# A change to a kernel

A Trainium2 kernel in Tile for eight cores. Each change is traced through the code before it is run; then its result is given, and at the end why.

## The inputs

From the reference program:

~~~python
D_MODEL = 2048
BATCH = 1
SEQ = 256
DEPTH = 2
N_EVEN = (DEPTH + 1) // 2
N_ODD = DEPTH // 2
EPS = 1e-6
DA_WIDTH = D_MODEL // 2
DA_HEADS = 8
DA_HEAD_DIM = DA_WIDTH // DA_HEADS // 2
DA_V_DIM = 2 * DA_HEAD_DIM
ROPE_DIM = DA_HEAD_DIM // 4
ROPE_THETA = 500000.0
Q_BLOCK = 128
RW_WIDTH = D_MODEL // 2
RW_HEAD = 64
RW_HEADS = RW_WIDTH // RW_HEAD
DECAY_LORA = 64
AAA_LORA = 64
GATE_LORA = 32
RW_IN = 3 * RW_WIDTH + DECAY_LORA + AAA_LORA + GATE_LORA
RW_GN_EPS = 64e-5
EVEN_IN = 3 * DA_WIDTH + RW_IN
EVEN_OUT = DA_WIDTH + RW_WIDTH
HG_EXPAND = 128
HG_HEADS = D_MODEL // HG_EXPAND
HG_HEAD_DIM = D_MODEL // HG_HEADS
HG_CHUNK = 64
ODD_IN = 4 * D_MODEL
FFN_HIDDEN = -(-8 * D_MODEL // (3 * 256)) * 256
kernel_name = "hybrid_diffattn_rwkv7_hgrn2_swiglu"
_drawn_inputs = setup_float32
def setup_float32(seed: int = 0) -> dict:
    key = jax.random.key(0)
    ks = iter(list(jax.random.split(key, 32)))
    nrm = lambda shape, scale: jax.random.normal(next(ks), shape, jnp.float32) * scale
    gain = lambda shape: 1.0 + nrm(shape, 0.02)
    D = D_MODEL
    return {
        "x": nrm((BATCH, SEQ, D), 1.0),
        "attn_norm_g": gain((DEPTH, D)),
        "ffn_norm_g": gain((DEPTH, D)),
        "final_norm_g": gain((D,)),
        "even_w_in": nrm((N_EVEN, D, EVEN_IN), D ** -0.5),
        "even_w_out": nrm((N_EVEN, EVEN_OUT, D), EVEN_OUT ** -0.5),
        "da_lambda": nrm((N_EVEN, 4, DA_HEAD_DIM), 0.1),
        "da_subln_g": gain((N_EVEN, DA_V_DIM)),
        "rw_mu": jax.random.uniform(next(ks), (N_EVEN, RW_IN), jnp.float32),
        "rw_w0": jax.random.uniform(next(ks), (N_EVEN, RW_WIDTH), jnp.float32, minval=-6.5, maxval=-1.5),
        "rw_w_up": nrm((N_EVEN, DECAY_LORA, RW_WIDTH), 0.1 * DECAY_LORA ** -0.5),
        "rw_a0": nrm((N_EVEN, RW_WIDTH), 0.1),
        "rw_a_up": nrm((N_EVEN, AAA_LORA, RW_WIDTH), 0.5 * AAA_LORA ** -0.5),
        "rw_g_up": nrm((N_EVEN, GATE_LORA, RW_WIDTH), GATE_LORA ** -0.5),
        "rw_k_k": 0.85 + nrm((N_EVEN, RW_WIDTH), 0.02),
        "rw_k_a": gain((N_EVEN, RW_WIDTH)),
        "rw_r_k": nrm((N_EVEN, RW_HEADS, RW_HEAD), 0.1),
        "rw_ln_w": gain((N_EVEN, RW_WIDTH)),
        "rw_ln_b": nrm((N_EVEN, RW_WIDTH), 0.01),
        "odd_w_in": nrm((N_ODD, D, ODD_IN), D ** -0.5),
        "odd_w_out": nrm((N_ODD, D, D), D ** -0.5),
        "hg_lower_bound": nrm((DEPTH, D), 1.0),
        "hg_norm_g": gain((N_ODD, HG_HEAD_DIM)),
        "ffn_w_gate": nrm((DEPTH, D, FFN_HIDDEN), D ** -0.5),
        "ffn_w_up": nrm((DEPTH, D, FFN_HIDDEN), D ** -0.5),
        "ffn_w_down": nrm((DEPTH, FFN_HIDDEN, D), FFN_HIDDEN ** -0.5),
    }
def setup_float32(seed=0):
    import zlib
    import numpy as np
    out = dict(_drawn_inputs(seed))
    spreads = {}
    factors = {'ffn_norm_g': 2.744,
     'final_norm_g': 2.94,
     'da_subln_g': 3.776,
     'rw_w_up': 8.0,
     'rw_a0': 2.874,
     'rw_k_k': 7.378,
     'rw_k_a': 5.749,
     'rw_ln_w': 6.233,
     'rw_ln_b': 8.0,
     'hg_norm_g': 7.559}
    for name, (base, spread) in spreads.items():
        noise = np.random.default_rng([zlib.crc32(name.encode()), seed]).standard_normal(out[name].shape)
        drawn = base * np.exp(spread * noise) if base else spread * noise
        out[name] = __import__('jax').numpy.asarray(drawn.astype(out[name].dtype))
    for name, factor in factors.items():
        out[name] = (out[name] * factor).astype(out[name].dtype)
    return out
def setup_inputs():
    return {k: jnp.asarray(v).astype(jnp.bfloat16) for k, v in setup_float32(0).items()}
~~~

## The kernel

This version passes the check below. Parts that the changes do not touch are left out, as marked.

~~~python
import math
import numpy as np
import concourse.bass as bass
from concourse import mybir
BF = mybir.dt.bfloat16
F32 = mybir.dt.float32
U8 = mybir.dt.uint8
AF = mybir.ActivationFunctionType
A = mybir.AluOpType
AX = mybir.AxisListType
C8 = ("core_a", "core_b", "hbm")
G8 = [list(range(8))]
D = 2048
S = 256
HID = 704
EPS = 1e-6
GN_EPS = 64e-5
LAM_INIT = 0.8 - 0.6 * math.exp(-0.3 * 0)
DECAY_C = 0.5 * math.exp(-0.5)
def input_shard_spec():
    return {
        "even_w_out": (None, None, C8),
# ... lines 23 to 69 left out
def kernel(tc, ins, outs):
    nc = tc.nc
    out = outs[0]
    V, SC, PE, GP = nc.vector, nc.scalar, nc.tensor, nc.gpsimd
    pid = nc.partition_id()
    from contextlib import ExitStack
    with ExitStack() as st:
# ... lines 77 to 79 left out
        tmp = st.enter_context(tc.sbuf_pool(name="tmp", bufs=2))
        ET = mybir.EngineType
# ... lines 82 to 89 left out
        def T(pool, shape, dt, tag=None, bufs=None):
            uid[0] += 1
            kw = {}
            if tag is not None:
                kw["tag"] = tag
            if bufs is not None:
                kw["bufs"] = bufs
            return pool.tile(shape, dt, name=f"{tag or 't'}_{uid[0]}", **kw)
        def MMP(dt=F32):
            return T(pools[0], [128, 512 if dt == F32 else 1024], dt, "mm")
        def SMP(dt=F32):
            return T(pools[1], [128, 512 if dt == F32 else 1024], dt, "sm")
# ... lines 102 to 160 left out
        def wload(o, i, lim=None, after=None):
            ins_ = nc.sync.dma_start(out=o, in_=i)
            ins_ = ins_.ins
            if lim is not None:
                tc.add_manual_dep(
# ... lines 166 to 168 left out
            if after is not None:
                tc.add_manual_dep(
# ... lines 171 to 174 left out
        def load_even(t, off, n, dyn=True):
            src = win[:, bass.ds(pid * 128 + off, n)] if dyn else win[:, off : off + n]
            wload(t, src.rearrange("(k p) n -> p k n", p=128))
            return t
        xgs = [T(act, [128, 8, 258], BF, f"xg{h}") for h in range(2)]
        xsl = xgs[0][:, 0:2, 0:256]
        def row(i):
            nm = ("rw_w0", "rw_a0", "rw_k_k", "rw_k_a", "rw_r_k", "rw_ln_w", "rw_ln_b")[i]
            src = ins[nm][:, :] if nm != "rw_r_k" else ins[nm][:, :, :].rearrange("a b c -> a (b c)")
            nc.sync.dma_start(out=prB[5 + i : 6 + i, :], in_=src)
# ... lines 185 to 195 left out
        w_qa = load_even(wA[:, 3], 0, 128)
        nc.sync.dma_start(out=cr[:], in_=cr_d[:, :])
        w_ka = load_even(wB[:, 0], 1024, 128)
        w_v = load_even(wA[:, 2], 5120, 128)
        nc.sync.dma_start(out=wup[0:32, 2, :], in_=ins["rw_g_up"][0])
        nc.sync.dma_start(out=prC[0:1, :], in_=ins["da_subln_g"][:, :])
        nc.sync.dma_start(out=prC[3:7, :], in_=ins["ffn_norm_g"][:, :].rearrange("l (m p) -> (l m) p", p=128))
        nc.sync.dma_start(
            out=prC[1:3, :], in_=ins["attn_norm_g"][1, bass.ds(pid * 256, 256)].rearrange("(m p) -> m p", p=128)
        )
        nc.sync.dma_start(out=prC[7:11, :], in_=ins["hg_lower_bound"][:, :].rearrange("l (m p) -> (l m) p", p=128))
        nc.sync.dma_start(out=prC[11:12, :], in_=ins["hg_norm_g"][:, :])
        nc.sync.dma_start(out=lamb[0:1, :], in_=ins["da_lambda"][:, :, :].rearrange("a b c -> a (b c)"))
        w_va = load_even(wB[:, 1], 2048, 128)
        nc.sync.dma_start(out=xsl, in_=x_in[:, bass.ds(pid * 256, 256)].rearrange("(h p) c -> p h c", p=128))
        nc.sync.dma_start(out=gfin[:], in_=ins["final_norm_g"][:].partition_broadcast(128))
        def load_sq(name, ap, lim):
            t = T(wp, [128, 16, 256], BF, name)
            for q in range(4):
                wload(t[:, 4 * q : 4 * q + 4, :], ap[q * 512 : (q + 1) * 512, :].rearrange("(k p) n -> p k n", p=128), lim)
            return t
        def load_gu(layer, lim, hold=()):
            ts = [T(wp, [128, 4, 2, HID], BF, f"wgu{g}") for g in range(4)]
            for q, nm in enumerate(("ffn_w_gate", "ffn_w_up")):
                for g in range(8):
                    if (q, g) in hold:
                        continue
                    wload(
                        ts[g // 2][:, 2 * (g % 2) : 2 * (g % 2) + 2, q, :],
                        ins[nm][layer, g * 256 : (g + 1) * 256, :].rearrange("(k p) n -> p k n", p=128),
                        lim,
                    )
            return ts
        wds = [T(wp, [128, 6, 1024], BF, f"wd{g}") for g in range(2)]
        def load_down(layer, lim, after=None):
            src = ins["ffn_w_down"][layer]
            for g in range(2):
                for q in range(2):
                    cs = slice(g * 1024 + q * 512, g * 1024 + q * 512 + 512)
                    ts_ = slice(q * 512, q * 512 + 512)
                    wload(wds[g][:, 0:3, ts_], src[0:384, cs].rearrange("(k p) n -> p k n", p=128), lim, after)
                    after = None
                    wload(wds[g][:, 3:5, ts_], src[384:640, cs].rearrange("(k p) n -> p k n", p=128), lim)
                    wload(wds[g][0:64, 5, ts_], src[640:704, cs], lim)
            return wds
        w_o0 = load_sq("w_o", ins["even_w_out"][0], 3)
        w_gu0 = load_gu(0, 3, tuple((1, g) for g in range(3, 8)))
        def rsqrt(o, ss, n, scale, eps, floor=None):
            t = T(tmp, [128, 8], F32, "rsq", 4)
            if floor is None:
                V.tensor_scalar(t[:, 0:n], ss, scale, eps, op0=A.mult, op1=A.add)
            else:
                V.tensor_scalar(t[:, 0:n], ss, floor, None, op0=A.max)
            GP.tensor_tensor(o, t[:, 0:n], mh[:, 0:n], op=A.pow)
        def gather(dst, src, stream):
            with tc.collective(replica_groups=G8, shared_outs=[dst[:]], sems=1, stream=stream) as cc:
                (r,) = cc.sems
                i = cc.remote_dma_broadcast_einops(dst[:], src[:], remote_sem=r, repeat="R p f -> S p R f")
                cc.wait_inc(r, i, acquire=[dst[:]])
        def alltoall(dst, src, stream):
            with tc.collective(replica_groups=G8, shared_outs=[dst], sems=1, stream=stream) as cc:
                (r,) = cc.sems
                i = cc.remote_dma_broadcast_einops(dst, src, remote_sem=r, rearrange="R p S f -> S p R f")
                cc.wait_inc(r, i, acquire=[dst])
# ... lines 260 to 270 left out
        for h in range(2):
            for e in range(2):
                V.memset(scs[h][e][:], 0.0)
        hTs = [T(act, [128, 6, 128], BF, f"hid{h}") for h in range(2)]
        for h in range(2):
            V.memset(hTs[h][64:128, 5, :], 0.0)
        for g in range(2):
            V.memset(wds[g][64:128, 5, :], 0.0)
        sqp = [T(psq, [128, 4, 128], F32, f"sq{h}") for h in range(2)]
        ttp = [T(psq, [128, 4, 128], F32, f"tt{h}") for h in range(2)]
        def warm(n, first=False):
            for i in range(n):
                PE.matmul(
                    fl(ttp[0])[:, 256:512], lhsT=zer[:, 0:128], rhs=zer[:], start=(first and i == 0), stop=True,
                    skip_group_check=True,
                )
        def warm2(n):
            ps = MMP()
            for i in range(n):
                PE.matmul(ps[:, 0:256], lhsT=zer[:, 0:128], rhs=zer[:], start=True, stop=True)
# ... lines 291 to 294 left out
        warm(2)
        hT0 = T(act, [128, 16, 256], BF, "hT0")
        mixg = [T(act, [128, 8, 256], BF, f"mixg{h}") for h in range(2)]
        mixes = [T(act, [128, 256], BF, f"mix{h}") for h in range(2)]
        pls = [T(act, [128, 258], BF, f"pl{h}") for h in range(2)]
        def evac0(h, g, pt, on_act):
            ts = slice(h * 128, h * 128 + 128)
            if on_act:
                for k in range(4):
                    kk_ = g * 4 + k
                    SC.activation(hT0[:, kk_, ts], pt[:, k * 128 : (k + 1) * 128], AF.Copy, scale=g0[:, kk_ : kk_ + 1])
            else:
                V.tensor_tensor(
                    hT0[:, g * 4 : g * 4 + 4, ts],
# ... lines 309 to 313 left out
        for h in range(2):
            ss = T(tmp, [128, 2], F32, "mx")
            jk = mixg[h][:].rearrange("p r f -> p (r f)")
            t = T(tmp, [128, 8], F32, "rsq", 4)
            rs = T(tmp, [128, 1], F32, "rs", 4)
            dg = T(tmp, [128, 128], BF, "dgb")
            SC.activation(jk[:, 0:1024], xt[h][:, 0:1024], AF.Square, accum_out=ss[:, 0:1])
            V.tensor_tensor_reduce(
                jk[:, 1024:2048], xt[h][:, 1024:2048], xt[h][:, 1024:2048], 1.0, 0.0, A.mult, A.add, ss[:, 1:2]
            )
            V.tensor_tensor(t[:, 1:2], ss[:, 0:1], ss[:, 1:2], op=A.add)
            V.tensor_scalar(t[:, 0:1], t[:, 1:2], 1.0 / D, EPS, op0=A.mult, op1=A.add)
            GP.tensor_tensor(rs[:], t[:, 0:1], mh[:, 0:1], op=A.pow)
            dgs.append((dg, rs))
            if h == 0:
                V.tensor_scalar(dg[:], identb, rs[:], None, op0=A.mult)
                V.tensor_copy(g0[:], psp[:, 0:16])
        for h in range(2):
            dg = dgs[h][0]
            for g in range(4):
                if h == 0 and g == 2:
                    V.tensor_scalar(dgs[1][0][:], identb, dgs[1][1][:], None, op0=A.mult)
                pt = MMP() if g % 2 else SMP()
                for k in range(4):
                    kk_ = g * 4 + k
# ... lines 339 to 344 left out
        def proj_some(ps, wt, c0, n, ks):
            for k in ks:
                PE.matmul(ps[0:n, 0:256], lhsT=wt[:, k, c0 : c0 + n], rhs=hT0[:, k, :], start=(k == 0), stop=(k == 15))
        def proj(wt, c0, n):
            ps = MMP()
            proj_some(ps, wt, c0, n, range(16))
            return ps
        def shifted(ps, i, n, name, dt=F32):
            o = T(l0, [128, 256], dt, name)
            SC.activation(o[0:n, :], ps[0:n, 0:256], AF.Copy, scale=pd[0:n, i : i + 1])
            V.scalar_tensor_tensor(
                o[0:n, 1:256], ps[0:n, 0:255], MU(i)[0:n], o[0:n, 1:256], op0=A.mult, op1=A.add
            )
            return o
        ps_k = proj(w_k, 0, 128)
        psp = SMP(BF)
# ... lines 361 to 363 left out
        MU = lambda i: pr[:, i : i + 1]
# ... lines 365 to 373 left out
        ksq = T(l0, [128, 256], BF, "ksq")
        SC.activation(ksq[:], kk0[:], AF.Square)
        rk = T(tmp, [128, 4], F32, "rk")
        ps_lo = MMP()
        proj_some(ps_lo, w_lo, 0, 128, range(16))
# ... lines 379 to 401 left out
        tw = T(l0, [128, 256], F32, "tw")
        SC.activation(tw[:], psz[:, 0:256], AF.Tanh, scale=0.5, bias=pd[:, 5:6])
        ta = T(l0, [128, 256], F32, "ta")
        SC.activation(ta[:], psz[:, 256:512], AF.Tanh, scale=0.5, bias=pd[:, 6:7])
        for h in range(2):
            V.tensor_tensor_scan(vs[:, h, 1:129], tw[:, h * 128 : h * 128 + 128], onesf[:], 0.0, op0=A.add, op1=A.add)
        ew = T(l0, [128, 2, 129], F32, "ew")
        SC.activation(ew[:], vs[:], AF.Exp, scale=-DECAY_C)
        iw = T(l0, [128, 2, 128], F32, "iw")
        SC.activation(iw[:], vs[:, :, 1:129], AF.Exp, scale=DECAY_C)
        bn = T(l0, [128, 256], F32, "bn")
        V.tensor_scalar(bn[:], ta[:], -0.5, -0.5, op0=A.mult, op1=A.add)
# ... lines 414 to 433 left out
        def tri_init(h):
            for e in range(2):
                PE.matmul(sqp[h][:, e, :], lhsT=ar[:, h, 0, :], rhs=bp[:, h, e, :], start=True, stop=True)
                PE.matmul(sqp[h][:, 2 + e, :], lhsT=bp[:, h, e, :], rhs=ar[:, h, 0, :], start=True, stop=True)
            V.copy_predicated(fl(ams[h]), maskA, fl(sqp[h]))
            cur[h] = ams[h]
        def tri_start(h):
            tb = T(l0, [128, 2, 128], BF, f"ttb{h}", 2)
            V.tensor_tensor(tb[:], ams[h][:, 2:4, :], identb.unsqueeze(1).broadcast_to([128, 2, 128]), op=A.add)
            tts[h] = tb
            for e in range(2):
                PE.matmul(
                    ttp[h][:, e, :], lhsT=identb, rhs=ams[h][:, 2 + e, :], start=(e == 0), stop=False, skip_group_check=True
                )
                PE.matmul(ttp[h][:, e, :], lhsT=identb, rhs=identb, start=False, stop=True, skip_group_check=True)
        def tri_square(h, last):
            for e in range(2):
                PE.matmul(sqp[h][:, e, :], lhsT=cur[h][:, 2 + e, :], rhs=cur[h][:, e, :], start=True, stop=True)
                if not last:
                    PE.matmul(sqp[h][:, 2 + e, :], lhsT=cur[h][:, e, :], rhs=cur[h][:, 2 + e, :], start=True, stop=True)
            n = 2 if last else 4
            sq = T(l0, [128, 4, 128], BF, f"sqs{h}", 2)
            (SC.copy if h == 0 else V.tensor_copy)(sq[:, 0:n, :], sqp[h][:, 0:n, :])
            cur[h] = sq
        def tri_update(h):
            for e in range(2):
                PE.matmul(
                    ttp[h][:, e, :], lhsT=cur[h][:, e, :], rhs=tts[h][:, e, :], start=False, stop=True, skip_group_check=True
                )
            tb = T(l0, [128, 2, 128], BF, f"ttb{h}", 2)
            (V.tensor_copy if h == 0 else SC.copy)(tb[:], ttp[h][:, 0:2, :])
            tts[h] = tb
        def score(h, e):
            ps = MMP()
            PE.matmul(ps[:, 0:128], lhsT=bp[:, h, e, :], rhs=ar[:, h, 1, :], start=True, stop=True)
            PE.matmul(
                ps[:, 128:384], lhsT=kp[:, h, e, :], rhs=ar[:, h].rearrange("p a t -> p (a t)"), start=True, stop=True
            )
            V.copy_predicated(fl(scs[h][e]), maskS, ps[:, 0:384])
# ... lines 473 to 476 left out
        def rw_x(h, step):
            if step == 0:
                px = T(psq, [128, 512], F32, "sq0")
                for e in range(2):
                    o = px[:, e * 64 : e * 64 + 64]
                    if h:
                        PE.matmul(o, lhsT=ar[:, h, 0, :], rhs=s0bd[:, e, :], start=True, stop=False)
                    PE.matmul(o, lhsT=scs[h][e][:, 1, :], rhs=vt[:, h, e * 64 : e * 64 + 64], start=(h == 0), stop=True)
                rh = T(l0, [128, 128], BF, f"rh{h}")
                SC.copy(rh[:], px[:, 0:128])
                xbs[h] = rh
            else:
                px = T(psq, [128, 512], F32, "tt1")
                for e in range(2):
# ... lines 491 to 497 left out
        def rw_state():
            pS = T(psq, [128, 512], F32, "sq0")
            for e in range(2):
                PE.matmul(pS[:, e * 64 : e * 64 + 64], lhsT=bk[:, e, :], rhs=xbs[0][:, e, :], start=True, stop=False)
                PE.matmul(
                    pS[:, e * 64 : e * 64 + 64], lhsT=bk[:, 2 + e, :], rhs=vt[:, 0, e * 64 : e * 64 + 64],
                    start=False, stop=True,
                )
            V.tensor_scalar(fl(s0bd), pS[:, 0:128], ew[:, 0, 128:129], None, op0=A.mult)
        ybs = [None, None]
        def rw_y(h):
            py = T(psq, [128, 512], F32, ("tt0", "sq1")[h])
            for e in range(2):
                o = py[:, e * 64 : e * 64 + 64]
                if h:
                    PE.matmul(o, lhsT=ar[:, h, 1, :], rhs=s0bd[:, e, :], start=True, stop=False)
                PE.matmul(o, lhsT=scs[h][e][:, 2, :], rhs=vt[:, h, e * 64 : e * 64 + 64], start=(h == 0), stop=False)
                PE.matmul(o, lhsT=scs[h][e][:, 0, :], rhs=xbs[h][:, e, :], start=False, stop=True)
            bs = T(tmp, [128, 2, 6], F32, "bs")
            mv = T(tmp, [128, 2, 2], F32, "mv")
            for e in range(2):
                V.bn_stats(bs[:, e, :], py[:, e * 64 : e * 64 + 64])
                V.bn_aggr(mv[:, e, :], bs[:, e, :])
            rs = T(tmp, [128, 2], F32, "rs2")
            rsqrt(rs[:], mv[:, :, 1], 2, 1.0, GN_EPS)
            ybs[h] = (py, mv, rs)
        def rw_yb(h):
            py, mv, rs = ybs[h]
            yb = T(l0, [128, 128], BF, "yb", 2)
            for e in range(2):
                V.tensor_scalar(
                    yb[:, e * 64 : e * 64 + 64], py[:, e * 64 : e * 64 + 64], mv[:, e, 0:1], rs[:, e : e + 1],
                    op0=A.subtract, op1=A.mult,
                )
            ybs[h] = yb
        def rw_fin(h):
            pt = SMP(BF)
            PE.transpose(pt[:, 0:128], ybs[h][:], identb)
            yt = T(l0, [128, 128], F32, "yt")
            V.scalar_tensor_tensor(yt[:], pt[:, 0:128], pr[:, 10:11], bo[:, h * 128 : h * 128 + 128], op0=A.mult, op1=A.add)
            return V.tensor_tensor(mixes[h][:, 128:256], yt[:], gt[:, h * 128 : h * 128 + 128], op=A.mult)
        def rope_a(ps):
            qb = T(l0, [128, 256], BF, "qb")
            SC.copy(qb[:], ps[:, 0:256])
            tt = T(l0, [128, 2, 256], F32, "pe")
            V.tensor_tensor(tt[:, 1, :], ps[:, 0:256], cosm, op=A.mult)
            return qb, tt
        def rope_b(qt, name, eng=GP):
            qb, tt = qt
            pp = SMP()
            PE.matmul(pp[:, 0:256], lhsT=rotT, rhs=qb[:], start=True, stop=True)
            V.tensor_tensor(tt[:, 0, :], pp[:, 0:256], sinm, op=A.mult)
            o = T(l0, [128, 256], BF, name)
            eng.tensor_tensor(o[:], tt[:, 0, :], tt[:, 1, :], op=A.add)
            return o
        va = T(l0, [128, 2, 128], BF, "va")
        wts = [None, None]
        sms, pes = [None, None], [None, None]
        def att_scores(h, parts=(0, 1)):
            kend = (h + 1) * 128
            if 0 in parts:
                ps = SMP()
                p3 = ps[:].rearrange("p (c k) -> p c k", c=2)
                for c in range(2):
                    PE.matmul(p3[:, c, 0:kend], lhsT=qr[:, h * 128 : h * 128 + 128], rhs=kc[:, c, 0:kend], start=True, stop=False)
                    PE.matmul(p3[:, c, kend - 128 : kend], lhsT=identb, rhs=maddb, start=False, stop=True)
                mx = T(tmp, [128, 2], F32, "mx")
                V.reduce_max(mx[:], p3[:, :, 0:kend], axis=AX.X)
                V.tensor_scalar(mx[:], mx[:], -0.125, None, op0=A.mult)
                sms[h] = (p3, mx)
            if 1 in parts:
                p3, mx = sms[h]
                sm = T(tmp, [128, 2], F32, "smx")
                pe = T(act, [128, 2, 256], F32, f"xt{h}")
                for c in range(2):
                    SC.activation(
                        pe[:, c, 0:kend], p3[:, c, 0:kend], AF.Exp, scale=0.125, bias=mx[:, c : c + 1], accum_out=sm[:, c : c + 1]
                    )
                sms[h], pes[h] = sm, pe
        ees = [None, None]
        def att_norm(h):
            kend = (h + 1) * 128
            sm, pe = sms[h], pes[h]
            rt = T(tmp, [128, 2], F32, "rt")
            V.reciprocal(sm[:, 1:2], sm[:, 1:2])
            V.scalar_tensor_tensor(rt[:, 0:1], sm[:, 0:1], nlam[:], sm[:, 1:2], op0=A.mult, op1=A.mult)
            V.scalar_tensor_tensor(rt[:, 1:2], sm[:, 0:1], EPS, sm[:, 0:1], op0=A.mult, op1=A.mult)
            wb = T(l0, [128, 256], BF, "wb", 2)
            V.scalar_tensor_tensor(wb[:, 0:kend], pe[:, 1, 0:kend], rt[:, 0:1], pe[:, 0, 0:kend], op0=A.mult, op1=A.add)
            wts[h] = wb
            ees[h] = rt
        def att_trans(h):
            kend = (h + 1) * 128
            pt = SMP(BF)
            for b in range(h + 1):
                PE.transpose(pt[:, b * 128 : b * 128 + 128], wts[h][:, b * 128 : b * 128 + 128], identb)
            wt = T(l0, [128, 256], BF, "wt", 2)
            SC.copy(wt[:, 0:kend], pt[:, 0:kend])
            wts[h] = wt
        obs = [None, None]
        def att_out(h):
            po = MMP() if h else SMP()
            for b in range(h + 1):
                PE.matmul(
                    po[:, 0:128], lhsT=wts[h][:, b * 128 : b * 128 + 128], rhs=va[:, b, :], start=(b == 0), stop=(b == h)
                )
            ss = T(tmp, [128, 1], F32, "ss", 4)
            SC.activation(junk[:, 0:128], po[:, 0:128], AF.Square, accum_out=ss[:])
            rs = T(tmp, [128, 1], F32, "rs", 4)
            t = T(tmp, [128, 8], F32, "rsq", 4)
            V.tensor_scalar(t[:, 0:1], ss[:], 1.0 / 128, ees[h][:, 1:2], op0=A.mult, op1=A.add)
            GP.tensor_tensor(rs[:], t[:, 0:1], mh[:, 0:1], op=A.pow)
            obs[h] = (po, rs)
        def att_ob(h):
            po, rs = obs[h]
            ob = T(l0, [128, 128], BF, "ob", 2)
            SC.activation(ob[:], po[:, 0:128], AF.Copy, scale=rs[:])
            obs[h] = ob
        def att_fin(h):
            pt = SMP(BF)
            PE.transpose(pt[:, 0:128], obs[h][:], identb)
            SC.activation(mixes[h][:, 0:128], pt[:, 0:128], AF.Copy, scale=pe2[:, 0:1])
        def lev_a(last=False, first=False):
            for h in range(2):
                tri_square(h, last)
                if first:
                    tri_start(h)
        def lev_b():
            for h in range(2):
                tri_update(h)
# ... lines 628 to 631 left out
        glx = shifted(ps_gl, 4, 32, "rkb")
        SC.activation(glx[0:32, :], glx[0:32, :], AF.Tanh, scale=0.5)
        GP.tensor_scalar(glt[0:32, :], glx[0:32, :], 0.5, 0.5, op0=A.mult, op1=A.add)
        proj_some(ps_q, w_qa, 0, 128, range(8, 16))
# ... lines 636 to 654 left out
        V.tensor_scalar(pe2[:, 0:1], pc[:, 0:1], 1.0 - LAM_INIT, None, op0=A.mult)
        lp = T(tmp, [128, 128], F32, "lp", 1)
        l4 = lamb[:].rearrange("p (a b c) -> p a b c", a=2, b=2)
        V.tensor_tensor(lp[:].rearrange("p (a c) -> p a c", a=2), l4[:, :, 0, :], l4[:, :, 1, :], op=A.mult)
        ld2 = T(tmp, [128, 2], F32, "ld2", 1)
        V.reduce_sum(ld2[:], lp[:].rearrange("p (a c) -> p a c", a=2), axis=AX.X)
        pt = SMP(BF)
        for e in range(2):
# ... lines 663 to 673 left out
        PE.matmul(psl[:, 0:2], lhsT=onesf[:], rhs=ld2[:], start=True, stop=True)
        le = T(tmp, [128, 2], F32, "le", 1)
        SC.activation(le[:], psl[:, 0:2], AF.Exp)
        nlam = T(cst, [128, 1], F32, "nlam")
# ... lines 678 to 682 left out
        proj_some(ps_v, w_v, 0, 128, range(4, 10))
        V.tensor_tensor(nlam[:], le[:, 1:2], le[:, 0:1], op=A.subtract)
        V.tensor_scalar(nlam[:], nlam[:], -LAM_INIT, None, op0=A.add)
        att_scores(0)
        lev_b()
        lev_a(last=True)
        proj_some(ps_v, w_v, 0, 128, range(10, 12))
        att_scores(1, (0,))
# ... lines 691 to 696 left out
        def proj_va(h, ks):
            for k in ks:
                PE.matmul(
                    pva[:, h * 128 : h * 128 + 128], lhsT=hT0[:, k, h * 128 : h * 128 + 128], rhs=w_va[:, k, :],
                    start=(k == 0), stop=(k == 15),
                )
# ... lines 703 to 732 left out
        rw_y(1)
        att_ob(0)
        att_out(1)
        SC.activation(bo[:], bo[:], AF.Identity, bias=pr[:, 11:12])
        att_fin(0)
        warm2(5)
        rw_yb(0)
        rw_fin(0)
        gather(mixg[0], mixes[0], "s0")
        att_ob(1)
        rw_yb(1)
        att_fin(1)
        warm2(2)
        rw_fin(1)
        gather(mixg[1], mixes[1], "s1")
        warm2(10)
        xres = T(act, [128, 2, 2, 128], F32, "xres")
        for h in range(2):
            psp = SMP(BF)
            for m in range(2):
                PE.transpose(psp[:, m * 128 : m * 128 + 128], xsl[:, h, m * 128 : m * 128 + 128], identb)
            V.tensor_copy(xres[:, h].rearrange("p m t -> p (m t)"), psp[:, 0:256])
        lbt = T(cst, [128, 2], F32, "lbt")
        V.tensor_tensor(lbt[:], pc[:, 9:11], pc[:, 7:9], op=A.subtract)
        SC.activation(lbt[:], lbt[:], AF.Tanh, scale=0.5)
        V.tensor_scalar(lbt[:], lbt[:], 0.5, 0.5, op0=A.mult, op1=A.add)
        V.tensor_scalar(pe2[:, 1:3], lbt[:], -0.5, 0.5, op0=A.mult, op1=A.add)
        V.tensor_scalar(pe2[:, 3:5], lbt[:], 0.5, 0.5, op0=A.mult, op1=A.add)
        V.tensor_scalar(pe2[:, 5:7], lbt[:], 0.5, -0.5, op0=A.mult, op1=A.add)
        p0x.close()
        pools[0] = st.enter_context(tc.psum_pool(name="pm1", bufs=5, reuse_waits="tile"))
        pools[1] = st.enter_context(tc.psum_pool(name="ps1", bufs=3, reuse_waits="tile"))
        pas = [T(act, [128, 8, 256], BF, f"xt{h}") for h in range(2)]
        pb_ = T(act, [128, 2, 8, 256], BF, "hT0")
        pbs = [pb_[:, h] for h in range(2)]
        def out_proj(h, wo, order, ps=None, ms=(0, 1)):
            if ps is None:
                ps = MMP()
            for m in ms:
                for i, (kt, r, j) in enumerate(order):
                    PE.matmul(
                        ps[:, m * 128 : m * 128 + 128], lhsT=wo[:, kt, m * 128 : m * 128 + 128],
                        rhs=mixg[h][:, r, j * 128 : j * 128 + 128], start=(i == 0), stop=(i == 15),
                    )
            return ps
        def hilo(pl, ss):
            V.tensor_copy(pl[:, 256:257], ss)
            return V.tensor_tensor(pl[:, 257:258], ss, pl[:, 256:257], op=A.subtract)
        sgs = [T(act, [128, 8, 2], BF, f"sg{h}") for h in range(2)]
        apart = [False, False]
        gates = [None, None]
        def gather_ap(dst, src, stream):
            with tc.collective(replica_groups=G8, shared_outs=[dst], sems=1, stream=stream) as cc:
                (r,) = cc.sems
                i = cc.remote_dma_broadcast_einops(dst, src, remote_sem=r, repeat="R p f -> S p R f")
                cc.wait_inc(r, i, acquire=[dst])
        def bound_a(h, ps, gcol, split=False):
            xr = xres[:, h].rearrange("p m t -> p (m t)")
            V.tensor_tensor(xr, xr, ps[:, 0:256], op=A.add)
            sq = T(tmp, [128, 256], BF, "sqx")
            SC.activation(sq[:], xr, AF.Square)
            pl = pls[h]
            for m in range(2):
                last = V.tensor_scalar(
                    pl[:, m * 128 : m * 128 + 128], xres[:, h, m, :], pc[:, gcol + m : gcol + m + 1], None, op0=A.mult
                )
            gates[h] = last
            apart[h] = split
            if split:
                gather_ap(xgs[h][:, :, 0:256], pl[:, 0:256], f"s{h}")
            return sq
        def bound_b(h, sq):
            pq = SMP()
            for m in range(2):
                PE.matmul(pq[:, 0:1], lhsT=sq[:, m * 128 : m * 128 + 128], rhs=onesb[:], start=(m == 0), stop=(m == 1))
            last = hilo(pls[h], pq[:, 0:1])
            if apart[h]:
                gather_ap(sgs[h][:], pls[h][:, 256:258], f"t{h}")
            else:
                gather(xgs[h], pls[h], f"s{h}")
            return last
        def boundary(h, ps, gcol, split=False):
            return bound_b(h, bound_a(h, ps, gcol, split))
        def token_ss(h):
            ss = T(tmp, [128, 1], F32, "ssg")
            V.reduce_sum(ss[:], sgs[h][:] if apart[h] else xgs[h][:, :, 256:258], axis=AX.XY)
            return ss
        def ffn_up(h, wgu, parts):
            xg = xgs[h]
            if 0 in parts:
                state[h] = [None, T(tmp, [128, HID], BF, "hb"), None]
            if state[h][0] is None and (1 in parts or 2 in parts):
                ss = token_ss(h)
                t = T(tmp, [128, 2], F32, "rsf")
                V.tensor_scalar(t[:, 0:1], ss[:], 4.0 / D, 4.0 * EPS, op0=A.mult, op1=A.add)
                V.tensor_scalar(t[:, 1:2], ss[:], 2.0 / D, 2.0 * EPS, op0=A.mult, op1=A.add)
                rr = T(tmp, [128, 2], F32, f"rr{h}")
                GP.tensor_tensor(rr[:], t[:], mh[:, 3:5], op=A.pow)
                state[h][0] = rr
            rr, hb, pg = state[h]
            def mm(o, q, c0, n):
                for k in range(16):
                    w = wgu[k // 4][:, k % 4, :, c0 : c0 + n] if q is None else wgu[k // 4][:, k % 4, q, c0 : c0 + n]
                    PE.matmul(
                        o, lhsT=xg[:, k // 2, (k % 2) * 128 : (k % 2) * 128 + 128], rhs=w, start=(k == 0), stop=(k == 15)
                    )
            def glu(g, u, c0, n):
                th = T(tmp, [128, 512], F32, "th")
                SC.activation(th[:, 0:n], g, AF.Tanh, scale=rr[:, 0:1])
                V.scalar_tensor_tensor(th[:, 0:n], th[:, 0:n], 1.0, g, op0=A.add, op1=A.mult)
                V.scalar_tensor_tensor(hb[:, c0 : c0 + n], u, rr[:, 1:2], th[:, 0:n], op0=A.mult, op1=A.mult)
            if 0 in parts:
                pg = MMP()
                mm(pg[:], 0, 0, 512)
                state[h][2] = pg
            if 1 in parts:
                pu = MMP()
                mm(pu[:], 1, 0, 512)
                glu(pg[:], pu[:], 0, 512)
            if 2 in parts:
                pr_ = MMP()
                mm(pr_[:, 0:384].rearrange("p (q n) -> p q n", q=2), None, 512, 192)
                glu(pr_[:, 0:192], pr_[:, 192:384], 512, 192)
        state = [None, None]
        def ffn_hid_a(h):
            hb = state[h][1]
            hT = hTs[h]
            pt = SMP(BF)
            for k in range(4):
                PE.transpose(pt[:, k * 128 : k * 128 + 128], hb[:, k * 128 : k * 128 + 128], identb)
            SC.copy(hT[:, 0:2, :], pt[:, 0:256].rearrange("p (k t) -> p k t", k=2))
            V.tensor_copy(hT[:, 2:4, :], pt[:, 256:512].rearrange("p (k t) -> p k t", k=2))
        def ffn_hid_b(h):
            hb = state[h][1]
            hT = hTs[h]
            pt = SMP(BF)
            PE.transpose(pt[:, 0:128], hb[:, 512:640], identb)
            PE.transpose(pt[0:64, 128:256], hb[:, 640:704], identb)
            SC.copy(hT[:, 4, :], pt[:, 0:128])
            V.tensor_copy(hT[0:64, 5, :], pt[0:64, 128:256])
        def ffn_hid(h):
            ffn_hid_a(h)
            ffn_hid_b(h)
        def ffn_down(h, wd, mid=None, hid=True):
# ... lines 877 to 880 left out
            for q in range(4):
# ... lines 882 to 888 left out
                if q % 2 == 0:
                    V.tensor_copy(dst, ps[:])
                else:
                    SC.copy(dst, ps[:])
                if q == 0 and mid is not None:
                    mid()
            alltoall(pbs[h], pa[:], f"s{h}")
        def ffn_sum(h):
            ps = MMP()
            for m in range(2):
                for r in range(8):
                    PE.matmul(
                        ps[:, m * 128 : m * 128 + 128], lhsT=pbs[h][:, r, m * 128 : m * 128 + 128], rhs=identb,
                        start=(r == 0), stop=(r == 7),
                    )
            return ps
        ord0 = [(j * 8 + r, r, j) for r in range(8) for j in range(2)]
        ord1 = [(2 * r + j, r, j) for r in range(8) for j in range(2)]
# ... lines 907 to 918 left out
        def load_odd(t, s_, after=None):
            for q in range(4):
                wload(
                    t[:, 4 * q : 4 * q + 4, :],
                    win1[q * 512 : (q + 1) * 512, bass.ds(pid * 256 + s_ * 2048, 256)].rearrange(
                        "(k p) n -> p k n", p=128
                    ),
                    5 if s_ in (0, 1) else 4,
                    after if q == 0 else None,
                )
        w1f = T(wp, [128, 16, 256], BF, "wC")
# ... lines 930 to 946 left out
        ffn_hid_b(1)
        ffn_down(1, w_d0, lambda: bound_b(0, sq0), False)
        l0x.close()
        l1 = st.enter_context(tc.sbuf_pool(name="l1", bufs=2, reuse_waits="tile"))
# ... lines 951 to 955 left out
        def hg_pj(h, w, ms=(0, 1), ps=None):
            if ps is None:
                ps = MMP()
            for m in ms:
                for k in range(16):
                    PE.matmul(
                        ps[:, m * 128 : m * 128 + 128], lhsT=w[:, k, m * 128 : m * 128 + 128],
                        rhs=xgs[h][:, k // 2, (k % 2) * 128 : (k % 2) * 128 + 128], start=(k == 0), stop=(k == 15),
                    )
            return ps
        def hg_stat(h):
            ss = token_ss(h)
            t = T(tmp, [128, 2], F32, "rsf")
            V.tensor_scalar(t[:, 0:1], ss[:], 1.0 / D, EPS, op0=A.mult, op1=A.add)
            V.tensor_scalar(t[:, 1:2], ss[:], 4.0 / D, 4.0 * EPS, op0=A.mult, op1=A.add)
            rr = T(l1, [128, 2], F32, "hrr")
            GP.tensor_tensor(rr[:], t[:], mh[:, 0:2], op=A.pow)
            dg = T(tmp, [128, 128], F32, "dg")
            V.tensor_scalar(dg[:], identf, rr[:, 0:1], None, op0=A.mult)
            hs[h].update(rr=rr, dg=dg)
        def hg_R(h):
            s = hs[h]
            ps = SMP()
            PE.matmul(ps[:, 0:128], lhsT=onesf[:], rhs=s["dg"][:], start=True, stop=True)
            R = T(l1, [128, 128], F32, "hR")
            SC.copy(R[:], ps[:, 0:128])
            s["R"] = R
        p2 = lambda ps: ps[:, 0:256].rearrange("p (m t) -> p m t", m=2)
        def hg_f(h):
# ... lines 985 to 987 left out
            V.tensor_tensor(th[:], p2(s["pf"]), Rb, op=A.mult)
            SC.activation(th[:], th[:], AF.Tanh, scale=0.5)
            lf = T(l1, [128, 2, 128], F32, "hlf")
            k = T(l1, [128, 2, 128], F32, "hk")
# ... lines 992 to 998 left out
        def hg_qev(h):
            s = hs[h]
            Rb = s["R"][:].unsqueeze(1).broadcast_to([128, 2, 128])
            q = T(l1, [128, 2, 128], F32, "hq")
            V.tensor_tensor(q[:], p2(s["pq"]), Rb, op=A.mult)
            s["q"] = q
        def hg_scan(h):
# ... lines 1006 to 1012 left out
            eq = T(l1, [128, 2, 128], F32, "heq")
            V.tensor_tensor(eq[:].rearrange("p e (j t) -> p e j t", j=4), b4, mid.broadcast_to([128, 2, 4, 32]), op=A.subtract)
            ek = T(l1, [128, 2, 128], BF, "hek")
            SC.activation(ek[:], eq[:], AF.Exp, scale=-1.0)
            ff = T(l1, [128, 2, 5, 4], F32, "hff")
            for e in range(2):
                me = b4[:, e, :, 15]
                V.tensor_tensor(
                    ff[:, e, 0:4, :], me.unsqueeze(2).broadcast_to([128, 4, 4]), me.unsqueeze(1).broadcast_to([128, 4, 4]),
                    op=A.subtract,
                )
                V.tensor_tensor(ff[:, e, 4, :], b[:, e, 127:128].broadcast_to([128, 4]), me, op=A.subtract)
            V.tensor_scalar(ff[:], ff[:], 0.0, None, op0=A.min)
            SC.activation(ff[:], ff[:], AF.Exp)
            SC.activation(eq[:], eq[:], AF.Exp)
            s.update(b=b, eq=eq, ek=ek, ff=ff)
        def hg_exp(h):
# ... lines 1030 to 1048 left out
            if h:
# ... lines 1050 to 1053 left out
                s["qi"] = qi
            else:
                kb = T(l1, [128, 2, 128], BF, "hkb", 1)
                GP.tensor_tensor(
# ... lines 1058 to 1061 left out
        def hg_ig(h, ks):
            s = hs[h]
            xg = xgs[h]
            if 0 in ks:
                s["pig"] = MMP()
            ps = s["pig"]
            for kt in ks:
                PE.matmul(
                    ps[:], lhsT=xg[:, kt // 2, (kt % 2) * 128 : (kt % 2) * 128 + 128], rhs=w1ig[:, kt, :],
                    start=(kt == 0), stop=(kt == 15),
                )
        def hg_one(h, q, ks):
            s = hs[h]
            if 0 in ks:
                s[f"p{q}"] = MMP()[:, 0:256]
            ps = s[f"p{q}"]
            for kt in ks:
                PE.matmul(
                    ps, lhsT=xgs[h][:, kt // 2, (kt % 2) * 128 : (kt % 2) * 128 + 128],
                    rhs=w1ig[:, kt, q * 256 : q * 256 + 256], start=(kt == 0), stop=(kt == 15),
                )
        def hg_iev(h):
            s = hs[h]
            it = T(l1, [128, 256], BF, "hi")
            SC.activation(it[:], s["p0"], AF.Copy, scale=s["rr"][:, 0:1])
            s["it"] = it
        def hg_gev(h):
            s = hs[h]
            gg = T(l1, [128, 256], F32, "hgg")
            SC.activation(gg[:], s["p1"], AF.Tanh, scale=s["rr"][:, 1:2])
            V.scalar_tensor_tensor(gg[:], gg[:], 1.0, s["p1"], op0=A.add, op1=A.mult)
            s["gg"] = gg
        def hg_igev(h):
            s = hs[h]
            s["p0"], s["p1"] = s["pig"][:, 0:256], s["pig"][:, 256:512]
            hg_iev(h)
            hg_gev(h)
# ... lines 1099 to 1111 left out
        def hg_out_a(h):
# ... lines 1113 to 1115 left out
            for e in range(2):
                o = po[:, e * 128 : e * 128 + 128]
                if h:
                    PE.matmul(o, lhsT=s["qi"][:, e, :], rhs=S1[:, e, :], start=True, stop=False)
                PE.matmul(o, lhsT=aTs[h][:, e, :], rhs=it[:, e * 128 : e * 128 + 128], start=(h == 0), stop=True)
            ss = T(l1, [128, 2], F32, "hss")
            for e in range(2):
                SC.activation(junk[:, 0:128], po[:, e * 128 : e * 128 + 128], AF.Square, accum_out=ss[:, e : e + 1])
            r2 = T(l1, [128, 2], F32, "hr2")
            rsqrt(r2[:], ss[:], 2, 1.0 / 128, EPS)
            s.update(po=po, r2=r2)
        def hg_out_b(h):
            s = hs[h]
            po, r2 = s["po"], s["r2"]
            V.tensor_scalar(r2[:], r2[:], s["rr"][:, 1:2], None, op0=A.mult)
            ob = T(l1, [128, 256], BF, "hob")
            for e in range(2):
                es = slice(e * 128, e * 128 + 128)
                V.scalar_tensor_tensor(ob[:, es], po[:, es], r2[:, e : e + 1], s["gg"][:, es], op0=A.mult, op1=A.mult)
            s["ob"] = ob
        def hg_state_a():
            s = hs[0]
            pt = SMP(BF)
            for e in range(2):
                PE.transpose(pt[:, e * 128 : e * 128 + 128], s["kb"][:, e, :], identb)
            kt_ = T(l1, [128, 256], BF, "hkt", 1)
            SC.copy(kt_[:], pt[:, 0:256])
            s["kt"] = kt_
        def hg_state_b():
            s = hs[0]
            pS = SMP()
            for e in range(2):
                PE.matmul(
                    pS[:, e * 128 : e * 128 + 128], lhsT=s["kt"][:, e * 128 : e * 128 + 128],
                    rhs=s["it"][:, e * 128 : e * 128 + 128], start=True, stop=True,
                )
            V.tensor_copy(S1[:].rearrange("p a b -> p (a b)"), pS[:, 0:256])
        def hg_fin(h):
            pt = SMP(BF)
            ob = hs[h]["ob"]
            for e in range(2):
                PE.transpose(pt[:, e * 128 : e * 128 + 128], ob[:, e * 128 : e * 128 + 128], identb)
            if h == 0:
                V.tensor_scalar(mixes[h][:], pt[:, 0:256], pc[:, 11:12], None, op0=A.mult)
            else:
                SC.activation(mixes[h][:], pt[:, 0:256], AF.Copy, scale=pc[:, 11:12])
        hg_stat(0)
        hs[0]["pf"] = hg_pj(0, w1f)
        hg_R(0)
        hg_f(0)
        hs[0]["pq"] = hg_pj(0, w1q)
        hg_qev(0)
        sq1 = bound_a(1, ffn_sum(1), 1, True)
        hg_scan(0)
        hg_ig(0, range(6))
        bound_b(1, sq1)
        hg_exp(0)
        hg_ig(0, range(6, 16))
        hg_stat(1)
        hg_igev(0)
        pf1 = hg_pj(1, w1f, (0,))
        hg_att(0)
        hg_state_a()
        hg_pj(1, w1f, (1,), pf1)
        hg_R(1)
        hs[1]["pf"] = pf1
        hg_out_a(0)
        hg_state_b()
        hg_f(1)
        pq1 = hg_pj(1, w1q)
        hs[1]["pq"] = pq1
        hg_qev(1)
        hg_out_b(0)
        hg_scan(1)
        hg_one(1, 0, range(8))
        hg_fin(0)
        gather(mixg[0], mixes[0], "s0")
        hg_one(1, 0, range(8, 16))
        hg_iev(1)
        hg_exp(1)
        hg_one(1, 1, range(11))
        hg_att(1, (0,))
        hg_one(1, 1, range(11, 13))
        hg_att(1, (1,))
        hg_one(1, 1, range(13, 16))
        hg_out_a(1)
        hg_gev(1)
        po0 = out_proj(0, w_o1, ord1)
        sq0 = bound_a(0, po0, 5, True)
        hg_out_b(1)
        hg_fin(1)
        gather(mixg[1], mixes[1], "s1")
        bound_b(0, sq0)
        warm2(5)
        def final_part(h, m, split):
            n = 128 if split else 256
            c0 = m * 128
            ps = MMP()
            for mm_ in ((m,) if split else (0, 1)):
                PE.matmul(
                    ps[:, mm_ * 128 - c0 : mm_ * 128 - c0 + 128], lhsT=xres[:, h, mm_, :], rhs=identf, start=(mm_ == m),
                    stop=False, skip_group_check=True,
                )
            for r in range(8):
                src = pbm[:, m, r, :] if split else pbs[h][:, r, :]
                PE.matmul(ps[:, 0:n], lhsT=identb, rhs=src, start=False, stop=(r == 7), skip_group_check=True)
            pl = pls[h]
            ss = T(tmp, [128, 1], F32, "ssf")
            sq = T(tmp, [128, 256], BF, "sqx")
            SC.activation(sq[:, 0:n], ps[:, 0:n], AF.Square, accum_out=ss[:])
            V.tensor_tensor(pl[:, c0 : c0 + n], ps[:, 0:n], gfin[:, c0 : c0 + n], op=A.mult)
            return ss
        def final_sum(h):
            ss = final_part(h, 0, False)
            hilo(pls[h], ss[:])
            apart[h] = False
            gather(xgs[h], pls[h], f"s{h}")
        pam = pas[1][:].rearrange("p r c -> p (r c)").rearrange("p (m r c) -> p m r c", m=2, r=8)
        pbm = pbs[1].rearrange("p r c -> p (r c)").rearrange("p (m r c) -> p m r c", m=2, r=8)
        def final_out(h):
            ss = token_ss(h)
            rs = T(tmp, [128, 1], F32, "rso")
            rsqrt(rs[:], ss[:], 1, 1.0 / D, EPS)
            xg = xgs[h]
            oh = out[0, h * 128 : h * 128 + 128, :].rearrange("p (r c) -> p r c", r=8)
            V.tensor_scalar(xg[:, 0:4, 0:256], xg[:, 0:4, 0:256], rs[:], None, op0=A.mult)
            nc.sync.dma_start(out=oh[:, 0:4], in_=xg[:, 0:4, 0:256])
            SC.activation(xg[:, 4:6, 0:256], xg[:, 4:6, 0:256], AF.Copy, scale=rs[:])
            V.tensor_scalar(xg[:, 6:8, 0:256], xg[:, 6:8, 0:256], rs[:], None, op0=A.mult)
            SC.dma_start(out=oh[:, 4:8], in_=xg[:, 4:8, 0:256])
        ffn_up(0, w_gu1, (0,))
        sq1 = bound_a(1, out_proj(1, w_o1, ord1), 5, True)
        ffn_up(0, w_gu1, (1,))
        w_d1 = load_down(1, 2, bound_b(1, sq1))
        ffn_up(1, w_gu1, (0,))
        ffn_up(0, w_gu1, (2,))
        ffn_up(1, w_gu1, (1,))
        ffn_hid(0)
        ffn_up(1, w_gu1, (2,))
        ffn_down(0, w_d1, lambda: ffn_hid(1), False)
        for m in range(2):
            for g in range(2):
                ps = MMP()
                for k in range(6):
                    PE.matmul(
                        ps[:], lhsT=hTs[1][:, k, :], rhs=w_d1[g][:, k, :].rearrange("p (r m c) -> p m r c", m=2, c=128)[:, m],
                        start=(k == 0), stop=(k == 5),
                    )
                dst = pam[:, m, 4 * g : 4 * g + 4, :].rearrange("p r c -> p (r c)")
                if g == 0:
                    V.tensor_copy(dst, ps[:])
                else:
                    SC.copy(dst, ps[:])
            alltoall(pbm[:, m], pam[:, m], ("s1", "t1")[m])
            if m == 0:
                final_sum(0)
        ss0 = final_part(1, 0, True)
        gather_ap(xgs[1][:, :, 0:128], pls[1][:, 0:128], "s1")
        ss1 = final_part(1, 1, True)
        V.tensor_tensor(ss1[:], ss1[:], ss0[:], op=A.add)
        hilo(pls[1], ss1[:])
        apart[1] = False
        gather_ap(xgs[1][:, :, 128:258], pls[1][:, 128:258], "t1")
        final_out(0)
        final_out(1)
~~~

## The check

Each version is built for the chip and then run in the instruction-level simulator with its race detector on. The run must end, and the outputs must be finite and agree with the reference within bounds. A version can fail by a data race, a semaphore race, a deadlock, NaN or inf, wrong values, a read of memory that it has not written, or a refusal by the build. The simulator fills memory that was never written with NaN and refuses most reads of bytes that still belong to an earlier tile. Tile gives a tile its slot at its first write; tiles of one tag take their slots in the order in which the code first writes them, while other ready work may be reordered; a deadlock over slots is found when the kernel is built.

## Change 1, to the kernel above

~~~diff
--- before.py
+++ after.py
@@ -775,9 +775,8 @@
                         rhs=mixg[h][:, r, j * 128 : j * 128 + 128], start=(i == 0), stop=(i == 15),
                     )
             return ps
-        def hilo(pl, ss):
-            V.tensor_copy(pl[:, 256:257], ss)
-            return V.tensor_tensor(pl[:, 257:258], ss, pl[:, 256:257], op=A.subtract)
+        def ssum(h):
+            return pls[h][:, 256:258].bitcast(F32)
         sgs = [T(act, [128, 8, 2], BF, f"sg{h}") for h in range(2)]
         apart = [False, False]
         gates = [None, None]
@@ -805,7 +804,7 @@
             pq = SMP()
             for m in range(2):
                 PE.matmul(pq[:, 0:1], lhsT=sq[:, m * 128 : m * 128 + 128], rhs=onesb[:], start=(m == 0), stop=(m == 1))
-            last = hilo(pls[h], pq[:, 0:1])
+            last = V.tensor_copy(ssum(h), pq[:, 0:1])
             if apart[h]:
                 gather_ap(sgs[h][:], pls[h][:, 256:258], f"t{h}")
             else:
@@ -815,7 +814,7 @@
             return bound_b(h, bound_a(h, ps, gcol, split))
         def token_ss(h):
             ss = T(tmp, [128, 1], F32, "ssg")
-            V.reduce_sum(ss[:], sgs[h][:] if apart[h] else xgs[h][:, :, 256:258], axis=AX.XY)
+            V.reduce_sum(ss[:], (sgs[h][:] if apart[h] else xgs[h][:, :, 256:258]).bitcast(F32), axis=AX.XY)
             return ss
         def ffn_up(h, wgu, parts):
             xg = xgs[h]
@@ -1227,7 +1226,7 @@
             return ss
         def final_sum(h):
             ss = final_part(h, 0, False)
-            hilo(pls[h], ss[:])
+            V.tensor_copy(ssum(h), ss[:])
             apart[h] = False
             gather(xgs[h], pls[h], f"s{h}")
         pam = pas[1][:].rearrange("p r c -> p (r c)").rearrange("p (m r c) -> p m r c", m=2, r=8)
@@ -1238,11 +1237,11 @@
             rsqrt(rs[:], ss[:], 1, 1.0 / D, EPS)
             xg = xgs[h]
             oh = out[0, h * 128 : h * 128 + 128, :].rearrange("p (r c) -> p r c", r=8)
-            V.tensor_scalar(xg[:, 0:4, 0:256], xg[:, 0:4, 0:256], rs[:], None, op0=A.mult)
-            nc.sync.dma_start(out=oh[:, 0:4], in_=xg[:, 0:4, 0:256])
-            SC.activation(xg[:, 4:6, 0:256], xg[:, 4:6, 0:256], AF.Copy, scale=rs[:])
-            V.tensor_scalar(xg[:, 6:8, 0:256], xg[:, 6:8, 0:256], rs[:], None, op0=A.mult)
-            SC.dma_start(out=oh[:, 4:8], in_=xg[:, 4:8, 0:256])
+            V.tensor_scalar(xg[:, 0:2, 0:256], xg[:, 0:2, 0:256], rs[:], None, op0=A.mult)
+            nc.sync.dma_start(out=oh[:, 0:2], in_=xg[:, 0:2, 0:256])
+            SC.activation(xg[:, 2:4, 0:256], xg[:, 2:4, 0:256], AF.Copy, scale=rs[:])
+            V.tensor_scalar(xg[:, 4:8, 0:256], xg[:, 4:8, 0:256], rs[:], None, op0=A.mult)
+            SC.dma_start(out=oh[:, 2:8], in_=xg[:, 2:8, 0:256])
         ffn_up(0, w_gu1, (0,))
         sq1 = bound_a(1, out_proj(1, w_o1, ord1), 5, True)
         ffn_up(0, w_gu1, (1,))
@@ -1272,8 +1271,7 @@
         ss0 = final_part(1, 0, True)
         gather_ap(xgs[1][:, :, 0:128], pls[1][:, 0:128], "s1")
         ss1 = final_part(1, 1, True)
-        V.tensor_tensor(ss1[:], ss1[:], ss0[:], op=A.add)
-        hilo(pls[1], ss1[:])
+        V.tensor_tensor(ssum(1), ss1[:], ss0[:], op=A.add)
         apart[1] = False
         gather_ap(xgs[1][:, :, 128:258], pls[1][:, 128:258], "t1")
         final_out(0)
~~~

### Trace

1. The diff, in order.
- Hunk 1: `hilo`, two VectorE writes into bf16 columns 256 and 257 of `pls[h]`, goes. `ssum(h)` arrives, an fp32 view of the same two columns.
- Hunk 2: in `bound_b`, one `V.tensor_copy(ssum(h), pq[:, 0:1])` replaces the two operations. It reads PSUM tag "sm".
- Hunk 3: `token_ss` reduces an fp32 view of `sgs[h]` or of `xgs[h][:, :, 256:258]`.
- Hunk 4: `final_sum` copies `ss` into `ssum(h)`.
- Hunk 5: `final_out` splits its eight r blocks 2/2/4 over VectorE, ScalarE and VectorE instead of 4/2/2. The output DMAs carry 0:2 and 2:8.
- Hunk 6: the final half-1 addition writes `ssum(1)` directly.
No tag, pool, semaphore or gather call changes.

2. Geometry of the `pls` view. `pls` is `T(act, [128, 258], BF, ...)`, so a row is 516 bytes. Columns 256:258 occupy bytes 512 to 515, which is one fp32 word at word 128 of the row. The Trainium skill's SBUF page requires an operand to start at a multiple of its element size. Byte 512 is a multiple of 4, and pool padding keeps the tile base aligned. The shape becomes [128, 1].

3. Geometry of the gathered views. `xgs[h]` is [128, 8, 258] bf16. Block r puts its word at byte 516r + 512: 512 for r = 0, 2576 for r = 4, 4124 for r = 7. Each is a multiple of 4. The outer step of 258 bf16 is 129 fp32, a whole number, so [128, 8, 1] with step 129 is expressible. The last word ends at 4128, the row's end. For `sgs[h]`, [128, 8, 2], the word for r lies at 4r, giving [128, 8, 1] with step 1. Could an odd row length have left a half-word step? 258 is even, so no.

4. Do the writers and readers agree on the encoding everywhere? Formerly the reader added sixteen bf16 numbers, hi and lo per core; now it adds eight fp32 words. Any surviving hi/lo writer would then be misread. The printed callers of `hilo` were `bound_b`, `final_sum` and the final half-1 tail, and all three are replaced. The only printed reader is `token_ss`, used by `ffn_up`, `hg_stat` and `final_out`. Lines 907 to 918 and 930 to 946 are left out, so a further direct use there cannot be seen. The printed set is consistent.

5. Split phase, first trip. `bound_a(..., True)` sends `pl[:, 0:256]` on stream s and sets `apart[h]`. `bound_b` writes the word at bytes 512 to 515, then `gather_ap(sgs[h][:], pls[h][:, 256:258], f"t{h}")` sends two bf16 columns. Source and destination are both bf16, so no cast takes place and the four bytes travel intact. Each receiver's `sgs[h][:, r, :]` gets core r's word. The wait carries `acquire=[dst]`, so the reduction reads after arrival.

6. Unsplit phase. `gather(xgs[h], pls[h], ...)` moves all 258 columns and block r receives bytes 516r to 516r+515. With `apart[h]` false, the read at 516r + 512 hits the word. For the final half 1, `gather_ap(xgs[1][:, :, 128:258], pls[1][:, 128:258], "t1")` carries 130 columns. These include the word, and `apart[1] = False` precedes `final_out(1)`. All eight words are written before they are read.

7. Does an fp32 write followed by a bf16 DMA read lose the dependency? Both name the same tile and the same bytes 512 to 515, and the tile history orders RAW and WAR. The old code had a second VectorE operation reading column 256 after the first wrote it. With one operation left, that same-engine dependency disappears. The earlier gather's read of the columns still precedes the new write through the same tile tracking.

8. `last` in `bound_b` was the subtract instruction and is now the copy. `load_down(1, 2, bound_b(1, sq1))` takes it as the manual-dependency source. The copy is still a VectorE instruction and returns an instruction the way `V.tensor_tensor` did, so the dependency keeps a source in the same place.

9. Operand legality. `V.tensor_copy(ssum(h), pq[:, 0:1])` reads fp32 from PSUM and writes SBUF, with one PSUM input. `final_sum` copies SBUF fp32 to SBUF fp32. `V.tensor_tensor(ssum(1), ss1[:], ss0[:], op=A.add)` has three fp32 [128, 1] operands in SBUF, all starting at partition 0, so the quadrant hazard of the VectorE page is not met. `reduce_sum` reads fp32 and writes fp32 `ss`, so no low-precision accumulation arises. Axis XY over 8 by 1 gives one value per partition.

10. Bit patterns. The low half of an fp32 sum, seen as bf16, is an arbitrary pattern. About one in 256 has an all-ones exponent and would look like NaN or inf. Which instruction interprets it as bf16? The two gathers carry it as bf16 but only move bytes. `token_ss` reads the fp32 view. `out_proj` reads `mixg`, and `ffn_up` and `hg_pj` read xgs columns up to `(k % 2) * 128 + 128` = 256, never 256:258. `final_out` scales `0:256` only and the output DMAs send `0:256`. No arithmetic sees the pattern. One exposure remains: a finiteness test applied to the bf16 contents of a DMA would trip here, since thousands of such words move. Nothing printed shows such a test on copies.

11. Values. The old pair hi + lo kept about 16 significant bits of the sum and the new word keeps 24. The scale factors `1.0 / D` and `4.0 / D` apply to the same total of eight per-core sums, so results move only by rounding.

12. `final_out`. VectorE scales blocks 0:2 and the sync DMA sends `oh[:, 0:2]`. ScalarE scales 2:4, VectorE scales 4:8, and the ScalarE-queue DMA sends `oh[:, 2:8]`. The union is 0:8 with no overlap. The second DMA reads blocks written by two engines, and Tile's tracking makes it wait on both. `rs` comes from `rsqrt` on GpSimd and is read by both engines after that write. `token_ss` reads columns 256:258 and the in-place scaling stops at 256, so the sum words are not scaled.

13. Slots. No `T(...)` call is added or removed, so the first-write order per tag stands. In the half-1 tail `ss1` is now only read after `final_part`; its tag "ssf" still has two buffers for `ss0` and `ss1`, and the preceding `final_sum(0)` value is consumed by its copy.

14. Forecast. No fault follows from the printed lines. The riskiest new access is the strided fp32 read of `xgs[h][:, :, 256:258]`, closed by the 516-byte step being exactly 129 words and by `gather` and `gather_ap` carrying columns 256:258 whole. The residual doubt is the NaN-looking low half inside a bf16 copy, which would fail as NaN. A pass is the likelier result.

Verdict before the run: it passes the check (chance of passing: 68 in 100).

### Result

The version produced NaN or inf.

~~~text
concourse.bass_interp.WorkerFailure: Worker process crashed during simulation: 3 (exit code 1)
Worker 3 raised bass_rust.NonfiniteError: pl0_52_274 has 2 nan elements, 0.78125%
~~~

## Trying a fix

Step 10's exposure is the fault. The message's 2 nan elements at 0.78125% make 256, the 128 by 2 bf16 slice `pls[0][:, 256:258]` that `bound_b` sends after `V.tensor_copy(ssum(h), ...)`. Every transfer carrying the word, including both wider gathers, needs an fp32 view.

~~~diff
--- before.py
+++ after.py
@@ -807,7 +807,7 @@
             last = V.tensor_copy(ssum(h), pq[:, 0:1])
             if apart[h]:
-                gather_ap(sgs[h][:], pls[h][:, 256:258], f"t{h}")
+                gather_ap(sgs[h][:].bitcast(F32), ssum(h), f"t{h}")
             else:
-                gather(xgs[h], pls[h], f"s{h}")
+                gather_ap(xgs[h][:].bitcast(F32), pls[h][:].bitcast(F32), f"s{h}")
             return last
         def boundary(h, ps, gcol, split=False):
@@ -1229,5 +1229,5 @@
             V.tensor_copy(ssum(h), ss[:])
             apart[h] = False
-            gather(xgs[h], pls[h], f"s{h}")
+            gather_ap(xgs[h][:].bitcast(F32), pls[h][:].bitcast(F32), f"s{h}")
         pam = pas[1][:].rearrange("p r c -> p (r c)").rearrange("p (m r c) -> p m r c", m=2, r=8)
         pbm = pbs[1].rearrange("p r c -> p (r c)").rearrange("p (m r c) -> p m r c", m=2, r=8)
@@ -1274,5 +1274,5 @@
         V.tensor_tensor(ssum(1), ss1[:], ss0[:], op=A.add)
         apart[1] = False
-        gather_ap(xgs[1][:, :, 128:258], pls[1][:, 128:258], "t1")
+        gather_ap(xgs[1][:, :, 128:258].bitcast(F32), pls[1][:, 128:258].bitcast(F32), "t1")
         final_out(0)
         final_out(1)
~~~

The sum travels as one finite fp32 word. In the wider gathers each other word takes its exponent from the odd bf16 column, which is finite, so no pair reads as NaN or inf. The views have 1, 129 and 65 words per row or block, all on 4-byte boundaries, and cover the same bytes. Streams and counts stay. The new risk is whether the collective accepts reinterpreted views as shared and acquired buffers; the reads in `token_ss` already built with such views. Chance of passing: 84 in 100.

The patched version passed the check.

The pass confirms that fp32 views of the same bytes satisfy the check. The program moves what it moved before, so the patch only quiets the check; nothing of the change is given up, and the patched version was not run on a chip. No run tested the wider-gather hunks alone. Three printed gather calls besides the split send cover the word, and all are patched.

## Why change 1 failed

The deciding rule of this check, borne out by the failing run and the pass: data that a gather like these sends must be finite in the dtype of the sending view, even when only copied. Before the change, `hilo` met it by writing two genuine bf16 numbers.

On a chip the copy moves the bytes unchanged and `token_ss` reads them as fp32, so only the checker objects.

The trace in hindsight. Step 10 reached the place and closed it wrongly. It worked out the one-in-256 chance, named "a finiteness test applied to the bf16 contents of a DMA", and set it aside with "Nothing printed shows such a test on copies." It took the lack of a printed test as a sign that copies are not tested. The printed check lists "NaN or inf" among the failures, beside its demand that the outputs be finite, and does not confine it to arithmetic, so data in transit was not excluded.

A count would have decided it: each send of sums carries 128 low halves, so about half a bad pattern is expected per core per send, and eight cores send several times. Escaping was improbable.

Step 5's "the four bytes travel intact" holds for the bytes but left the dtype of the sending view untested. Step 14 ranked the strided fp32 read as riskiest and made this a "residual doubt"; the bf16 send deserved first place. The alignment arithmetic in steps 2 and 3 holds, and the pass of the patched version, which uses the same fp32 reads, bears it out together with step 11's numerical argument.

To carry over. When a change packs fp32 bits into columns of a bf16 tile, find every access that still reads them as bf16, copies and sends included, and count how many low halves can look like NaN or inf to a checker that tests data on the way.
